# A change to a kernel

A Trainium2 kernel in raw Bass. Each change is traced through the code before it is run; then its result is given, and at the end why.

## The inputs

From the reference program:

~~~python
D_MODEL = 1024
BATCH = 1
SEQ = 2048
DEPTH = 1
CHUNK = 64
Q_BLOCK = 128
MLA_HEADS = 8
MLA_NOPE = 64
MLA_ROPE = 32
MLA_V = 64
MLA_Q_RANK = 256
MLA_KV_RANK = 128
ROPE_THETA = 10000.0
D_MLA = MLA_HEADS * MLA_V
HG_HEADS = 4
HG_DK = 128
HG_DV = 128
D_HG = HG_HEADS * HG_DV
D_MIX = D_MLA + D_HG
IN_SIZES = (MLA_Q_RANK, MLA_KV_RANK, MLA_ROPE, HG_HEADS * HG_DK, HG_HEADS * HG_DV, HG_HEADS * HG_DK, HG_HEADS * HG_DV)
IN_COLS = sum(IN_SIZES)
N_GROUPS = 4
EXPERTS_PER_GROUP = 8
N_EXPERTS = N_GROUPS * EXPERTS_PER_GROUP
TOP_K = 2
D_EXPERT = 512
MOE_BLOCK = 128
RMS_EPS = 1e-6
LN_EPS = 1e-5
ALPHA = (2.0 * DEPTH) ** 0.25
BETA = (8.0 * DEPTH) ** -0.25
kernel_name = "hybrid_mla_hgrn2_hiermoe_deepnorm"
~~~

The reference program's inputs, by name, type and shape:

~~~text
x: float32 [1, 2048, 1024]
positions: int32 [1, 2048]
w_in: float32 [1, 1024, 2464]
q_norm_g: float32 [1, 256]
w_uq: float32 [1, 256, 768]
kv_norm_g: float32 [1, 128]
w_ukv: float32 [1, 128, 1024]
mla_out_g: float32 [1, 512]
hg_lb_logits: float32 [2, 512]
hg_norm_g: float32 [1, 128]
w_out: float32 [1, 1024, 1024]
ln1_g: float32 [1, 1024]
ln1_b: float32 [1, 1024]
w_router_group: float32 [1, 1024, 4]
b_router_group: float32 [1, 4]
w_router_expert: float32 [1, 1024, 32]
b_router_expert: float32 [1, 32]
w1: float32 [1, 32, 1024, 512]
w3: float32 [1, 32, 1024, 512]
w2: float32 [1, 32, 512, 1024]
ln2_g: float32 [1, 1024]
ln2_b: float32 [1, 1024]
~~~

## The kernel

This version passes the check below. Parts that the changes do not touch are left out, as marked.

~~~python
from contextlib import ExitStack
import numpy as np
import concourse.bass as bass
from concourse import mybir
F32 = mybir.dt.float32
I32 = mybir.dt.int32
U32 = mybir.dt.uint32
F32R = mybir.dt.float32r
ALU = mybir.AluOpType
ACT = mybir.ActivationFunctionType
AX = mybir.AxisListType.X
P = 128
SEQ, DM = 2048, 1024
KT = DM // P
# ... lines 15 to 18 left out
NG, EPG = 4, 8
NE = NG * EPG
DE = 512
NT = SEQ // P
# ... lines 23 to 47 left out
LATE = 4
EARLY = (NT - LATE) // 2
CHOOSE, PLACE = 21, 16
# ... lines 51 to 56 left out
        self.op, self.cell, self.sem = op, cell, sem
# ... lines 58 to 64 left out
def since(eng, sem, count):
    if not isinstance(count, int) or count > 0:
        eng.wait_ge(sem, count)
# ... lines 68 to 121 left out
def phase_a(nc, t, d):
    with ExitStack() as ctx:
        sb = lambda name, shape, dt=F32: ctx.enter_context(nc.sbuf_tensor(name, shape, dt))
        sems = []
        def sem(name):
            sems.append(nc.alloc_semaphore(name))
            return sems[-1]
        psum = lambda name: ctx.enter_context(nc.psum_tensor(name, [P, 512], F32))
# ... lines 130 to 159 left out
        PAIR = ((B[0], B[1]), (U[0], U[1]))
# ... lines 161 to 187 left out
        with nc.Block() as block:
# ... lines 189 to 384 left out
            def _(act):
# ... lines 386 to 417 left out
                def span(m, last):
# ... lines 419 to 452 left out
                    for i in range(2):
                        act.wait_ge(k_turned, m * 2 + 1 + i)
                        nc.scalar.copy(kt[:, i], heads(U[2 + i])).then_inc(kt_ready, 1)
# ... lines 456 to 464 left out
                def raws(j):
                    first, second = PAIR[j % 2]
# ... lines 467 to 470 left out
                    for n in range(2):
                        b = first[:, n * SPAN:(n + 1) * SPAN]
                        nc.scalar.copy(raw(j, n), b).then_inc(c_raw, 1)
                        nc.scalar.square(csq[:, j % 2, n, :], b).then_inc(c_sq, 1)
                    act.wait_ge(c_done, 2 * j + 2)
                    nc.scalar.copy(raw(j, 2), second[:, 0:SPAN]).then_inc(c_raw, 1)
                    nc.scalar.square(csq[:, j % 2, 2, :], second[:, 0:SPAN]).then_inc(c_sq, 1)
                    nc.scalar.copy(t["krp"][:, j * SPAN:(j + 1) * SPAN], second[:, SPAN:2 * SPAN]).then_inc(kr_ready, 1)
# ... lines 479 to 500 left out
            def _(v):
                def x_part(l):
                    for n in range(2):
                        at = slice(n * (KT // 2), (n + 1) * (KT // 2))
                        v.wait_ge(xh_ready, l * 2 + 1 + n)
                        v.tensor_tensor(xl[0][:, at], xt[:, at], xh[0][:, at].bitcast(F32), ALU.subtract).then_inc(xl_ready, 1)
                def split_half(part, w, k, n):
                    v.wait_ge(w_hi, part * 2 + 1 + k // (KT // 2))
                    lo = wl[w][:, k:k + KT // 2, 0:n]
                    v.tensor_tensor(lo, lo.bitcast(F32), wh[w][:, k:k + KT // 2, 0:n].bitcast(F32), ALU.subtract).then_inc(w_lo, 1)
# ... lines 511 to 513 left out
                def split_c():
                    for k in range(0, KT, KT // 2):
# ... lines 516 to 519 left out
                        v.tensor_tensor(wh["f"][:, at, W_F:W_KR + P], wl["f"][:, at, shared].bitcast(F32), wh["f"][:, at, shared].bitcast(F32),
                                        ALU.subtract).then_inc(w_lo, 1)
                bounds = [0]
                def step(ins):
                    bounds[0] += 1
                    ins.then_inc(bound, 1)
                    v.wait_ge(bound, bounds[0])
# ... lines 527 to 545 left out
                def span(m, last):
# ... lines 547 to 575 left out
                    v.tensor_tensor(lmx[:, :, 1:NC + 1], b4[:, :, :, C - 1], b4[:, :, :, C // 2 - 1], ALU.subtract).then_inc(carry, 1)
# ... lines 577 to 584 left out
                    v.tensor_tensor(bc, bc, mid, ALU.subtract).then_inc(centred, 1)
# ... lines 586 to 718 left out
def phase_b(nc, t, d):
    with ExitStack() as ctx:
        sb = lambda name, shape, dt=F32: ctx.enter_context(nc.sbuf_tensor(name, shape, dt))
        t["spent"] = []
        def sem(name):
            t["spent"].append(nc.alloc_semaphore(name))
            return t["spent"][-1]
        psum = lambda name, n=512: ctx.enter_context(nc.psum_tensor(name, [P, n], F32))
# ... lines 727 to 749 left out
        exp_done = sem("exp_done"); turned = sem("turned"); t_hi = sem("t_hi"); t_lo = sem("t_lo"); weighed = sem("weighed")
# ... lines 751 to 765 left out
        with nc.Block() as block:
# ... lines 767 to 791 left out
            def _(pe):
# ... lines 793 to 850 left out
                def turn(u):
# ... lines 852 to 859 left out
                    ins.then_inc(turned, 1)
# ... lines 861 to 879 left out
                def fold(n):
                    pe.wait_ge(o_copied, n + 1)
                    for i in range(2):
                        ins = pe.matmul(O[n % 2][:, 2 * P + i * VD:2 * P + (i + 1) * VD], oT[:, n % 2, i * P:(i + 1) * P], t["stack"][:],
                                        start=True, stop=True)
                    ins.then_inc(o_folded, 1)
# ... lines 886 to 902 left out
            def _(act):
                for c in range(4):
                    act.wait_ge(folded, c + 1)
                    for x in range(2):
                        half = slice(64 - 64 * x, 128 - 64 * x)
                        nc.scalar.copy(kh[half, x, c * 512:(c + 1) * 512], S[c][half, :]).then_inc(rope_copied, 1)
                def copy(p):
                    kind, h, c = p
                    m, at = PREP_NO[p], slice(c * 512, (c + 1) * 512)
                    b = S[S_AT["prep", p] % 4]
                    act.wait_ge(prep, m + 1)
                    if kind == "q":
                        half, no = slice(h % 2 * 64, h % 2 * 64 + 64), chunk_no(p)
                        if no >= 2:
                            act.wait_ge(q_lo, no - 1)
                        nc.scalar.copy(qst[half, no % 2], b[half, :]).then_inc(q_copied, 1)
                    elif kind == "k":
                        for x in range(2):
                            half = slice(x * 64, x * 64 + 64)
                            nc.scalar.copy(kh[half, key_slot(h + x), at], b[half, :]).then_inc(k_copied, 1)
                    else:
                        for x in range(2):
                            nc.scalar.copy(vs[:, (h + x) % 3, 4 * c:4 * c + 4, 0:VD],
                                           b[:].rearrange("p (i x c) -> p x i c", i=4, x=2)[:, x]).then_inc(v_hi, 1)
                def round_q(p):
# ... lines 928 to 930 left out
                    nc.scalar.copy(qh[:, no % QRING], qst[:, no % 2]).then_inc(q_hi, 1)
                def exp(n, i, j):
                    w, tile = width(n, i, j), 2 * n + i
                    if j == 0:
                        act.wait_ge(nmx_ready, tile + 1)
                        if n >= 2:
                            act.wait_ge(turned, UNIT_AT[n - 1])
# ... lines 938 to 941 left out
                def cast(u):
                    act.wait_ge(turned, u + 1)
# ... lines 944 to 946 left out
                    nc.scalar.copy(ph[:, u % RING, 0:w], T[u % NTB][:, 0:w]).then_inc(t_hi, 1)
                def copy_o(n):
# ... lines 949 to 951 left out
                    nc.scalar.copy(oT[:, n % 2], O[n % 2][:, 0:2 * P]).then_inc(o_copied, 1)
# ... lines 953 to 977 left out
            def _(pool):
                for no in range(NQC):
                    pool.wait_ge(q_hi, no + 1)
                    nc.gpsimd.tensor_tensor(ql[:, no % QRING], qst[:, no % 2], qh[:, no % QRING].bitcast(F32), ALU.subtract).then_inc(q_lo, 1)
# ... lines 982 to 987 left out
            def _(v):
# ... lines 989 to 991 left out
                def rope_rest(c):
                    for x in range(2):
                        half, at = slice(64 - 64 * x, 128 - 64 * x), slice(c * 512, (c + 1) * 512)
                        v.wait_ge(rope_copied, 2 * c + 1 + x)
                        v.tensor_tensor(kl[half, x, at], S[c][half, :], kh[half, x, at].bitcast(F32), ALU.subtract).then_inc(rope_lo, 1)
# ... lines 997 to 1014 left out
                def split_k(p):
                    kind, h, c = p
                    at, b = slice(c * 512, (c + 1) * 512), S[S_AT["prep", p] % 4]
                    for x in range(2):
                        half = slice(x * 64, x * 64 + 64)
                        v.wait_ge(k_copied, K_AT[PREP_NO[p]] + 1 + x)
                        v.tensor_tensor(kl[half, key_slot(h + x), at], b[half, :], kh[half, key_slot(h + x), at].bitcast(F32),
                                        ALU.subtract).then_inc(k_lo, 1)
                def split_v(p):
# ... lines 1024 to 1026 left out
                    for x in range(2):
                        rows = vs[:, (h + x) % 3, 4 * c:4 * c + 4]
                        v.tensor_tensor(rows[:, :, VD:2 * VD], b[:].rearrange("p (i x c) -> p x i c", i=4, x=2)[:, x],
                                        rows[:, :, 0:VD].bitcast(F32), ALU.subtract).then_inc(v_lo, 1)
# ... lines 1031 to 1050 left out
                def rest(u):
                    w = len(pair_halves(*UNITS[u])) * P
                    v.wait_ge(t_hi, u + 1)
                    v.tensor_tensor(pl[:, u % RING, 0:w], T[u % NTB][:, 0:w], ph[:, u % RING, 0:w].bitcast(F32),
                                    ALU.subtract).then_inc(t_lo, 1)
# ... lines 1056 to 1061 left out
                def divide(n):
# ... lines 1063 to 1067 left out
                    v.tensor_tensor(a[:, n % 4], O[n % 2][:, 2 * P:2 * P + 2 * VD].rearrange("p (i c) -> p i c", i=2),
                                    rin[:, both].unsqueeze(2).broadcast_to([P, 2, VD]), ALU.mult).then_inc(a_ready, 1)
# ... lines 1070 to 1085 left out
def choose(v, go, t, s, pair, w):
    logits = t["lg"][:, pair, :]
# ... lines 1088 to 1108 left out
def ranked(v, go, t, s, ranks, w):
    for i in range(w):
        go(v.tensor_tensor(s["rk"][:, i], ranks[:, 0, i], t["carry"][:], ALU.add))
        go(v.tensor_tensor(t["carry"][:], ranks[:, 1, i], t["carry"][:], ALU.add))
def spots(v, go, t, s, pair, w):
    four = lambda a: a.unsqueeze(3).broadcast_to([P, 2, w, P])
    go(v.tensor_tensor(s["pr"][:], t["oh"][:, :, pair, :], s["rk"][:].unsqueeze(1).broadcast_to([P, 2, w, NE]), ALU.mult))
# ... lines 1116 to 1122 left out
    go(v.tensor_copy(t["q"][:, :, pair], s["qq"][:]))
    go(v.tensor_tensor(t["at_row"][:, :, pair, :], t["rows"][:, R_BLOCK:R_BLOCK + P].unsqueeze(1).unsqueeze(1).broadcast_to([P, 2, w, P]),
                       four(s["sl"][:]), ALU.is_equal))
    go(v.tensor_tensor(t["at_tok"][:, :, pair, :], t["at_row"][:, :, pair, :].bitcast(F32),
                       t["token"][:, pair].unsqueeze(1).unsqueeze(3).broadcast_to([P, 2, w, P]), ALU.mult))
def route_scratch(sb, w):
    return {n: sb(f"r{w}_{n}", [P] + shape) for n, shape in (
        ("gmax", [w]), ("geq", [w, NG]), ("ix", [w]), ("eq", [w, NE]), ("e1", [w, NE]), ("e2", [w, NE]), ("m1", [w]), ("m2", [w]), ("both", [w, NE]),
        ("rk", [w, NE]), ("pr", [2, w, NE]), ("sl", [2, w]), ("qq", [2, w]), ("ranks", [2, w, NE]))}
class Chain:
    def __init__(self, eng, sem, base):
        self.eng, self.sem, self.base, self.n = eng, sem, base, 0
# ... lines 1135 to 1138 left out
def phase_c(nc, t, d):
    with ExitStack() as ctx:
        sb = lambda name, shape, dt=F32: ctx.enter_context(nc.sbuf_tensor(name, shape, dt))
        sem = lambda name: ctx.enter_context(nc.semaphore(name))
        psum = lambda name, n=512: ctx.enter_context(nc.psum_tensor(name, [P, n], F32))
        wr, rb, ga = (t[n] for n in ("wr", "rb", "ga"))
        g1 = sb("g1", [P, DM]); b1 = sb("b1", [P, DM])
        c_loaded = sem("c_loaded")
# ... lines 1147 to 1153 left out
        an = sb("an", [P, 2, 512])
        ah = sb("anT_hi", [P, 2, 4, P], F32R); al = sb("anT_lo", [P, 2, 4, P], F32R)
        hp = sb("hp", [P, 2, DM])
        st = sb("st", [P, 2, 2, 6])
# ... lines 1158 to 1164 stand in the diff
        L = psum("cL")
        r_loaded = sem("r_loaded"); x_loaded = sem("xc_loaded")
# ... lines 1167 to 1173 stand in the diff
        hd = d["h"].rearrange("(s i p) n -> s i p n", p=P, i=2)
        STEPS = NT // 2
        held = sem("hold_c")
        rs = route_scratch(sb, 2)
        r_consts = sem("route_consts"); routed = sem("route_steps"); cleared = sem("carry_cleared"); counted = sem("pair_counted")
        GROUP = CHOOSE + PLACE
        pair_at = lambda p: slice(2 * p, 2 * p + 2) if isinstance(p, int) else bass.ds(2 * p, 2)
# ... lines 1181 to 1184 left out
        def rows_of(m):
            return t["rts_first"] if isinstance(m, int) and m == 0 else rts
        def words(n):
            if n < 4:
                return t["wo_raw"][:, n]
            return hp[:, n - 4] if n < 6 else hT[:, n - 6].rearrange("p k n -> p (k n)")
        def steps(eng, step):
            step(0, True, False)
            step(1, False, False)
            with eng.Fori(2, STEPS - 1) as m:
                step(m, False, False)
            step(STEPS - 1, False, True)
        with nc.Block() as block:
            @block.sync
            def _(sp):
# ... lines 1200 to 1205 left out
                for name, src in (("wr", d["w_router"].rearrange("(k p) n -> p k n", p=P)), ("rb", d["b_router"].broadcast_to([P, NG + NE]))):
                    sp.dma_start(t[name][:], src).then_inc(c_loaded, 16)
                sp.dma_start(xs[:], xd[0]).then_inc(x_loaded, 16)
                sp.dma_start(g1[:], d["ln1_g"].broadcast_to([P, DM])).then_inc(g_loaded, 16)
                sp.dma_start(b1[:], d["ln1_b"].broadcast_to([P, DM])).then_inc(g_loaded, 16)
                for name in ("rows", "before", "token"):
                    sp.dma_start(t[name][:], d[name]).then_inc(r_consts, 16)
                def step(m, last):
                    if not last and (not isinstance(m, int) or m > 0):
                        sp.wait_ge(rl_ready, m * 2 + 2)
                        sp.dma_start(rts[:], rT[:, :, bass.ds((m + 1) * 2 * P, 2 * P)]).then_inc(r_loaded, 16)
                    if not last:
                        sp.wait_ge(a_norm, m * 2 + 2)
                        sp.dma_start(ap[:], ad[m + 1]).then_inc(a_loaded, 16)
                    for i in range(2):
                        if i == 1 and not last:
                            sp.wait_ge(res, m * 4 + 4)
                            sp.dma_start(xs[:], xd[m + 1]).then_inc(x_loaded, 16)
                        sp.wait_ge(h_ready, m * 2 + 1 + i)
                        sp.dma_start(hd[m, i], hp[:, i]).then_inc(stored[i], 16)
                        sp.dma_start(zd[m, i], hp[:, i]).then_inc(stored[i], 16)
                step(0, False)
                with sp.Fori(1, STEPS - 1) as m:
                    step(m, False)
                step(STEPS - 1, True)
                for i in range(2):
                    sp.wait_ge(stored[i], 32 * STEPS)
            @block.tensor
            def _(pe):
                def share(m, i, part):
                    if part == 1 and (not isinstance(m, int) or m > 0):
                        pe.wait_ge(res, m * 4 + 2 * i - 2)
                    opening = i == 0 and part == 1 and isinstance(m, int) and m == 0
                    if i == 0 and part == 0 and isinstance(m, int) and m == 0:
# ... lines 1240 to 1243 left out
                    for half in range(2):
                        at = slice(half * 512, (half + 1) * 512)
# ... lines 1246 to 1259 left out
                def turn_a(m, i):
                    pe.wait_ge(a_norm, m * 2 + i + 1)
                    if i > 0 or not isinstance(m, int) or m > 0:
                        pe.wait_ge(ah_ready, m * 2 + i)
                        pe.wait_ge(al_ready, m * 2 + i)
                    for k in range(4):
                        ins = pe.transpose(A[0][:, k * P:(k + 1) * P], an[:, i, k * P:(k + 1) * P], t["ident"][:])
# ... lines 1267 to 1285 stand in the diff
                    pe.matmul(L[:, 64:64 + 2 * NE], t["before"][:], both, start=True, stop=True)
                    pe.matmul(L[:, 64 + 2 * NE:64 + 4 * NE], t["ones"][:], both, start=True, stop=True).then_inc(counted, 1)
                def begin():
                    share(0, 0, 1)
                    share(0, 1, 1)
                    turn_a(0, 0)
                    turn_a(0, 1)
# ... lines 1293 to 1319 stand in the diff
                    if isinstance(m, int) and m == 0:
                        act.wait_ge(t["rts_first_loaded"], 16)
                    else:
# ... lines 1323 to 1332 stand in the diff
                            act.wait_ge(a_sum, m * 2 + i)
                        act.wait_ge(a_loaded, m * 16 + 16)
                        nc.scalar.activation(an[:, i, :], ap[:, i, :], ACT.Square,
                                             accum_out=ass[:, i:i + 1]).then_inc(a_sum, 1)
                    act.wait_ge(a_sum, m * 2 + 2)
                    if not first:
                        act.wait_ge(a_rs, m)
                    nc.scalar.activation(ars[:], ass[:], ACT.Sqrt, scale=1.0 / 512, bias=t["cols"][:, C_REPS:C_REPS + 1]).then_inc(a_root, 1)
                def norm_a(m, first):
                    act.wait_ge(a_rs, m + 1)
                    for i in range(2):
                        if not first:
                            act.wait_ge(a_turned, m * 2)
                        nc.scalar.activation(an[:, i, :], ap[:, i, :], ACT.Copy, scale=ars[:, i:i + 1]).then_inc(a_norm, 1)
                def step(m, first, last):
                    for i in range(2):
                        act.wait_ge(a_turned, m * 2 + 1 + i)
                        if not first:
                            act.wait_ge(mixed, m * 2 + i - 1)
                        nc.scalar.copy(ah[:, i], A[0][:].rearrange("p (k n) -> p k n", k=4)).then_inc(ah_ready, 1)
                    if not last:
                        measure_a(m + 1, False)
                    for i in range(2):
                        act.wait_ge(aggr, m * 2 + 1 + i)
                        if not first:
# ... lines 1358 to 1369 stand in the diff
                        split_r(0, 1)
                        measure_a(0, True)
                        norm_a(0, True)
                        act.wait_ge(ga_loaded, 16)
                    act.wait_ge(w_loaded[n], 16)
                    if k < 4:
                        nc.scalar.activation(wh[:, k], words(n), ACT.Copy, scale=ga[:, k:k + 1]).then_inc(wh_ready, 1)
# ... lines 1377 to 1383 stand in the diff
                with pool.Fori(0, STEPS) as m:
                    for i in range(2):
                        pool.wait_ge(h_steps, m * 4 + 2 * i + 2)
                        nc.gpsimd.tensor_tensor(hp[:, i], hp[:, i], b1[:], ALU.add).then_inc(h_ready, 1)
            @block.vector
# ... lines 1389 to 1400 stand in the diff
                def split_a(m, i):
                    v.wait_ge(ah_ready, m * 2 + i + 1)
                    v.tensor_tensor(al[:, i], A[0][:].rearrange("p (k n) -> p k n", k=4), ah[:, i].bitcast(F32),
                                    ALU.subtract).then_inc(al_ready, 1)
                def invert(m):
                    v.wait_ge(a_root, m + 1)
                    v.reciprocal(ars[:], ars[:]).then_inc(a_rs, 1)
                def step(m, first, last):
                    split_a(m, 0)
# ... lines 1410 to 1415 stand in the diff
                        v.wait_ge(mixed, m * 2 + 1 + i)
                        v.wait_ge(x_loaded, m * 16 + 16)
                        if not first:
                            v.wait_ge(stored[i], m * 32)
                            v.wait_ge(h_turned, m * 4 + 2 * i - 2)
                        for half in range(2):
                            sl = slice(half * 512, (half + 1) * 512)
# ... lines 1423 to 1434 left out
                        v.tensor_scalar(hp[:, i], hp[:, i], mv[:, i, 0:1], rstd[:, i:i + 1], ALU.subtract, ALU.mult).then_inc(h_steps, 1)
                        v.wait_ge(h_steps, m * 4 + 2 * i + 1)
                        if first and i == 0:
                            v.wait_ge(g_loaded, 32)
                        v.tensor_tensor(hp[:, i], hp[:, i], g1[:], ALU.mult).then_inc(h_steps, 1)
                        if i == 0 and not first:
# ... lines 1441 to 1447 stand in the diff
                                spots(v, go, t, rs, pair_at(m - 2), 2)
# ... lines 1449 to 1459 stand in the diff
                        split_r(0, 1)
                        invert(0)
                        v.wait_ge(ga_loaded, 16)
                    v.wait_ge(wh_ready, n + 1)
                    if k < 4:
                        v.scalar_tensor_tensor(wl[:, k], words(n), ga[:, k:k + 1], wh[:, k].bitcast(F32),
                                               ALU.mult, ALU.subtract).then_inc(wl_ready, 1)
                    else:
# ... lines 1468 to 1482 stand in the diff
        sem = lambda name: ctx.enter_context(nc.semaphore(name))
        rows = t["rows"]
        s = route_scratch(sb, LATE)
        gexp, ee = sb("d_exps", [P, NT, NG]), sb("ee", [P, NT])
        pgrp = sb("pgrp", [P, NT]); den = sb("den", [P, NT]); scaled = sb("d_gates", [P, 2, NT])
        nblk = sb("nblk", [P, NE]); over = sb("d_over", [P, 2, NT]); bend = sb("bend", [P, NE]); bbeg = sb("bbeg", [P, NE])
        where = sb("where", [P, 2, NT, NE]); bb = sb("bb", [P, 2, NT])
        at_blk = sb("at_blk", [P, 2, NT, NBP], F32R); at_gate = sb("at_gate", [P, 2, NT, 2, NBP], F32R)
        scaled_hi = sb("d_gates_hi", [P, 2, NT], F32R); scaled_lo = sb("d_gates_lo", [P, 2, NT])
        past = sb("past", [P, NE]); full = sb("full", [P, 1]); tails = sb("tails", [P, NRP])
        order = sb("order", [P, NRP + 3]); packed = sb("packed", [P, NRP])
        pad = sb("d_pad", [P, NBP]); away = sb("d_away", [P, NBP])
        rk = ctx.enter_context(nc.psum_tensor("dW", [P, 2, LATE, NE], F32))
        tk = ctx.enter_context(nc.psum_tensor("dT", [P, 512], F32))
        sh = ctx.enter_context(nc.psum_tensor("dS", [P, 512], F32))
        xr = ctx.enter_context(nc.psum_tensor("dX", [P, 512], F32))
        listed = sem("d_listed"); copied = sem("residual_copied"); steps = sem("dve_d_steps"); exps = sem("d_exps_done"); ranks = sem("d_ranks")
        tokens = sem("d_tokens"); gates = sem("d_shares")
        idx_ready, gathered = t["idx_ready"], t["gathered"]
        late = slice(NT - LATE, NT)
        at = {}
        nc.clear_and_free_semaphores(t["spent"])
        with nc.Block() as block:
            @block.vector
            def _(v):
                go = Chain(v, steps, 0)
                def step(ins, name=None):
                    go(ins)
                    if name:
                        at[name] = go.n
                rest = slice(NBP, 2 * NRP)
# ... lines 1514 to 1517 left out
                v.wait_ge(ranks, 1)
# ... lines 1519 to 1522 left out
                step(v.tensor_tensor_scan(bend[:], t["ones"][:, 0:NE], nblk[:], 0.0, ALU.mult, ALU.add))
                step(v.tensor_tensor(bbeg[:], bend[:], nblk[:], ALU.subtract))
                spots(v, go, t, s, late, LATE)
                every = lambda a: a.unsqueeze(1).unsqueeze(1).broadcast_to([P, 2, NT, NE])
# ... lines 1527 to 1586 left out
            def _(pe):
# ... lines 1588 to 1590 left out
                pe.matmul(rk[:, 1].rearrange("p n e -> p (n e)"), t["ones"][:], b, start=True, stop=True).then_inc(ranks, 1)
# ... lines 1592 to 1605 left out
            def _(pool):
                pool.wait_ge(idx_ready, 1)
                Hold("add", t["cell"], t["hold_e"])(nc.gpsimd, 0)
                nc.gpsimd.indirect_dma_start(out=t["xg"][:, 0], out_offset=None, in_=d["h"],
                                             in_offset=bass.IndirectOffsetOnAxis(ap=t["idx"][:, 0:1], axis=0)).then_inc(gathered, 16)
            @block.sync
            def _(sp):
                for name, k in (("w1", KT), ("w3", KT), ("w2", DE // P)):
                    src = d[name][0]
                    with sp.Fori(0, 1) as zero:
                        sp.dma_start(t[name + "_raw"][:, bass.ds(zero + k, k)].bitcast(F32), src).then_inc(t[name + "_loaded"], 16)
                sp.dma_start(d["z"][SEQ:SEQ + P], d["h"][0:P]).then_inc(copied, 16)
                sp.wait_ge(copied, 16)
def phase_e(nc, t, d):
    with ExitStack() as ctx:
        sb = lambda name, shape, dt=F32: ctx.enter_context(nc.sbuf_tensor(name, shape, dt))
        sem = lambda name: ctx.enter_context(nc.semaphore(name))
        psum = lambda name, n=512: ctx.enter_context(nc.psum_tensor(name, [P, n], F32))
# ... lines 1624 to 1678 left out
        def cell(eng, name, r):
# ... lines 1680 to 1703 left out
        with nc.Block() as block:
            @block.sync
            def _(sp):
                def load(w, e, side):
                    sp.dma_start(w.words(side).bitcast(F32), w.src[bass.ds(e, 1)].rearrange("o p k n -> p (o k) n")).then_inc(w.loaded[side], 16)
# ... lines 1709 to 1721 left out
                for name, src in (("g2", "ln2_g"), ("b2", "ln2_b")):
                    sp.dma_start(t[name][:], d[src].broadcast_to([P, DM])).then_inc(t["ln2_loaded"], 16)
# ... lines 1724 to 1733 left out
            def _(pool):
                hold = Hold("add", t["cell"], held)
                def hold_tail(before):
                    pool.wait_ge(t_held, before)
                    nc.gpsimd.tensor_tensor(t["cell"][:, 5:6], t["cell"][:, 4:5], t["cell"][:, 4:5], ALU.add).then_inc(t_held, 1)
                def gather(r, side, before):
# ... lines 1740 to 1745 left out
                    nc.gpsimd.indirect_dma_start(out=xg[:, side], out_offset=None, in_=d["h"],
                                                 in_offset=bass.IndirectOffsetOnAxis(ap=idx[:, 2 * side:2 * side + 1], axis=0)).then_inc(gathered, 16)
                def gather_tail(r, side, lo, scattered):
# ... lines 1749 to 1751 left out
                    nc.gpsimd.indirect_dma_start(out=xgt[:], out_offset=None, in_=d["h"],
                                                 in_offset=bass.IndirectOffsetOnAxis(ap=idx[0:TAIL, 2 * side + 1:2 * side + 2], axis=0)).then_inc(t_gathered, 16)
# ... lines 1754 to 1778 left out
                nc.gpsimd.indirect_dma_start(out=yt, out_offset=None, in_=d["h"],
                                             in_offset=bass.IndirectOffsetOnAxis(ap=idx[0:TAIL, 1:2], axis=0)).then_inc(t_stored, 16)
# ... lines 1781 to 1793 left out
            def _(pe):
# ... lines 1795 to 1818 left out
                def first(r, tails):
# ... lines 1820 to 1871 left out
                def second_tail(r, lo, turned, hi=w2.hi):
                    low = rest(w2, r)
                    pe.wait_ge(xl_ready, turned)
# ... lines 1875 to 1889 left out
                def turn_up_tail(lo, turned):
                    pe.wait_ge(t_sum, summed(lo, "up"))
                    pe.wait_ge(xs_lo, turned + 1)
# ... lines 1893 to 1917 left out
            def _(act):
                def x_part(r):
                    for n in range(2):
                        act.wait_ge(x_turned, r * 2 + 1 + n)
                        nc.scalar.copy(xh[:, 4 * n:4 * n + 4, :], four(X[n][:])).then_inc(xh_ready, 1)
                def split_hi(w, r, side, free, count):
# ... lines 1924 to 1926 left out
                    for half in range(2):
                        at = slice(half * (w.k // 2), (half + 1) * (w.k // 2))
                        nc.scalar.copy(w.hi[:, at], w.words(side)[:, at].bitcast(F32)).then_inc(w.hi_ready if half else w.hi_half, 1)
                def split_first(r, side, half):
# ... lines 1931 to 1935 left out
                    nc.scalar.copy(w1.hi[:, at], w1.words(side)[:, at].bitcast(F32)).then_inc(w1.hi_ready if half else w1.hi_half, 1)
                def x_tail(lo):
                    act.wait_ge(t_turned, lo + 2)
                    act.wait_ge(t_h, lo * len(H_DONE) + 1)
                    nc.scalar.copy(xs[:, :, 0:TAIL], eight(Z[:])).then_inc(xs_hi, 1)
# ... lines 1941 to 1946 left out
                def y_tail(lo):
# ... lines 1948 to 1950 left out
                    nc.scalar.copy(yt[:, 512:], X[1][TAIL:P, :]).then_inc(t_y_low, 1)
                def u_part(r):
# ... lines 1953 to 1955 left out
                    nc.scalar.copy(uh, four(U[:])).then_inc(uh_ready, 1)
                def u_tail(lo):
                    act.wait_ge(t_up_turned, lo + 2)
                    act.wait_ge(t_y, lo + 1)
                    nc.scalar.copy(us[:, :, 0:TAIL], four(Z[:, 0:K2 * TAIL])).then_inc(us_hi, 1)
                def h_tail(lo):
                    act.wait_ge(t_h, h_done(lo, "h1"))
                    act.wait_ge(t_up_turned, lo + 1)
                    nc.scalar.copy(upt[:], H1[TAIL:P, :]).then_inc(t_low, 1)
# ... lines 1965 to 1967 left out
                    nc.scalar.copy(gpt[:], H3[TAIL:P, :]).then_inc(t_low, 1)
# ... lines 1969 to 1990 left out
                def close(side):
# ... lines 1992 to 1994 left out
                    for half in range(2):
                        at = slice(half * (K2 // 2), (half + 1) * (K2 // 2))
                        nc.scalar.copy(last_hi[:, at], w2.words(side)[:, at].bitcast(F32)).then_inc(w2.hi_ready if half else w2.hi_half, 1)
# ... lines 1998 to 2005 left out
            def _(v):
# ... lines 2007 to 2009 left out
                def x_part(r):
                    for n in range(2):
                        v.wait_ge(xh_ready, r * 2 + 1 + n)
                        v.tensor_tensor(xl[:, 4 * n:4 * n + 4, :], four(X[n][:]), xh[:, 4 * n:4 * n + 4, :].bitcast(F32),
                                        ALU.subtract).then_inc(xl_ready, 1)
                def split_lo(w, r, side):
                    for half in range(2):
                        at = slice(half * (w.k // 2), (half + 1) * (w.k // 2))
                        v.wait_ge(w.hi_ready if half else w.hi_half, r + 1)
                        v.tensor_tensor(w.words(side)[:, at], w.words(side)[:, at].bitcast(F32), w.hi[:, at].bitcast(F32),
                                        ALU.subtract).then_inc(w.lo_ready if half else w.lo_half, 1)
                def x_tail(lo):
                    v.wait_ge(xs_hi, lo + 2)
                    v.tensor_tensor(xs[:, :, TAIL:P], eight(Z[:]), xs[:, :, 0:TAIL].bitcast(F32), ALU.subtract).then_inc(xs_lo, 1)
                def y_part(r, lo):
# ... lines 2025 to 2028 left out
                    v.tensor_scalar(sidx[:], t["home"][:].rearrange("p (a n) -> p a n", a=2)[:, :, bass.ds(r, 1)], 0.0, None, ALU.add).then_inc(home_ready, 1)
# ... lines 2030 to 2037 left out
                def u_part(r):
                    v.wait_ge(uh_ready, r + 1)
                    v.tensor_tensor(ul, four(U[:]), uh.bitcast(F32), ALU.subtract).then_inc(ul_ready, 1)
                def u_tail(lo):
                    v.wait_ge(us_hi, lo + 2)
                    v.tensor_tensor(us[:, :, TAIL:P], four(Z[:, 0:K2 * TAIL]), us[:, :, 0:TAIL].bitcast(F32), ALU.subtract).then_inc(us_lo, 1)
                def gate(r):
# ... lines 2045 to 2047 left out
                    v.tensor_scalar(gcol[:], t["share"][:, bass.ds(r, 1)], 1.0, None, ALU.mult).then_inc(gate_ready, 1)
                def h_tail(r, lo):
                    v.wait_ge(t_sum, lo * len(SUM) + 1)
                    v.tensor_scalar(gcolt[:], t["share"][0:TAIL, bass.ds(NRP + r, 1)], 1.0, None, ALU.mult).then_inc(t_sum, 1)
# ... lines 2052 to 2086 left out
                def close(side):
                    for half in range(2):
                        at = slice(half * (K2 // 2), (half + 1) * (K2 // 2))
                        v.wait_ge(w2.hi_ready if half else w2.hi_half, last + 1)
                        v.tensor_tensor(w2.words(side)[:, at], w2.words(side)[:, at].bitcast(F32), last_hi[:, at].bitcast(F32),
                                        ALU.subtract).then_inc(w2.lo_ready if half else w2.lo_half, 1)
# ... lines 2093 to 2100 left out
def phase_f(nc, t, d):
    with ExitStack() as ctx:
        sb = lambda name, shape, dt=F32: ctx.enter_context(nc.sbuf_tensor(name, shape, dt))
        sem = lambda name: ctx.enter_context(nc.semaphore(name))
# ... lines 2105 to 2116 left out
        with nc.Block() as block:
# ... lines 2118 to 2132 left out
            def _(act):
# ... lines 2134 to 2150 left out
                nc.scalar.copy(gp[:], g2[:]).then_inc(gain_ready, 1)
# ... lines 2152 to 2166 left out
            def _(v):
                hold = Hold("memset", t["cell"], held_v)
                def moment(i):
                    mean, less = mv[:, i, 0:1], mv[:, i, 1:2]
                    v.wait_ge(sums, i + 1)
                    v.scalar_tensor_tensor(less, mean, mean, s2[:, i:i + 1], ALU.mult, ALU.subtract).then_inc(spread, 1)
# ... lines 2173 to 2207 left out
def build(nc, d):
    with ExitStack() as ctx:
# ... lines 2210 to 2218 left out
        t["w_in_loaded"] = [ctx.enter_context(nc.semaphore(f"w_in_loaded{i}")) for i in range(len(W_PARTS) + 2)]
        t["x_loaded"] = ctx.enter_context(nc.semaphore("x_loaded"))
        t["rts_first_loaded"] = ctx.enter_context(nc.semaphore("rts_first_loaded"))
# ... lines 2222 to 2302 left out
~~~

## The check

Each version is built for the chip and then run in the instruction-level simulator with its race detector on. The run must end, and the outputs must be finite and agree with the reference within bounds. A version can fail by a data race, a semaphore race, a deadlock, NaN or inf, wrong values, a read of memory that it has not written, or a refusal by the build. The simulator fills memory that was never written with NaN and refuses most reads of bytes that still belong to an earlier tile.

## Change 1, to the kernel above

~~~diff
--- before.py
+++ after.py
@@ -1158,7 +1158,10 @@
         mv = sb("mv", [P, 2, 2])
         sd = sb("sd", [P, 2])
         rstd = sb("rstd", [P, 2])
-        hT = sb("hT", [P, 2, KT, P])
+        with ExitStack() as staging:
+            hT = staging.enter_context(nc.sbuf_tensor("hT", [P, 2, KT, P], F32))
+        hTh = sb("hT_hi", [P, KT, 2, P], F32R); hTl = sb("hT_lo", [P, KT, 2, P], F32R)
+        ws = sb("wr_split", [P, KT, P], F32R); lgT = sb("lg_turned", [P, 2 * P])
         A = [psum(f"cA{i}") for i in range(1)]
         M = [psum(f"cM{i}") for i in range(4)]
         H = [psum(f"cH{i}") for i in range(2)]
@@ -1167,7 +1170,8 @@
         a_loaded = sem("a_loaded"); g_loaded = sem("ln1_loaded"); a_sum = sem("a_sum"); a_root = sem("a_root"); a_rs = sem("a_rs"); a_norm = sem("a_norm"); a_turned = sem("a_turned"); ah_ready = sem("ah_ready"); al_ready = sem("al_ready"); rh_ready = sem("rh_ready"); rl_ready = sem("rl_ready"); wh_ready = sem("wh_ready"); wl_ready = sem("wl_ready")
         mixed = sem("mixed"); res = sem("res"); stats = sem("stats"); aggr = sem("aggr"); root = sem("root"); rstd_ready = sem("rstd_ready")
         normed = sem("normed"); h_steps = sem("h_steps"); h_ready = sem("h_ready"); stored = [sem("h_stored0"), sem("h_stored1")]
-        h_turned = sem("h_turned"); hT_dve = sem("hT_dve"); hT_act = sem("hT_act"); l_done = sem("l_done"); l_ready = sem("l_ready")
+        h_turned = sem("h_turned"); hT_lo = sem("hT_lo_ready"); hT_hi = sem("hT_hi_ready"); l_done = sem("l_done"); l_ready = sem("l_ready")
+        l_out = sem("l_out"); l_folded = sem("l_folded"); ws_cleared = sem("ws_cleared"); ws_hi = sem("ws_hi_ready"); ws_lo = sem("ws_lo_ready")
         rT = d["rT"].rearrange("(h p) n -> p h n", p=P)
         xd = d["x"][0].rearrange("(s i p) n -> s p i n", p=P, i=2)
         ad = d["a"].rearrange("(s i p) n -> s p i n", p=P, i=2)
@@ -1267,19 +1271,27 @@
                     ins.then_inc(a_turned, 1)
                 def route(n, i):
                     pe.wait_ge(h_ready, n + 1)
-                    pe.wait_ge(hT_dve, n)
-                    pe.wait_ge(hT_act, n)
+                    since(pe, hT_lo, n * 2)
                     for half in range(2):
                         for k in range(4):
                             ins = pe.transpose(H[half][:, k * P:(k + 1) * P], hp[:, i, (4 * half + k) * P:(4 * half + k + 1) * P], t["ident"][:])
                         ins.then_inc(h_turned, 1)
-                def logits(n, i):
-                    pe.wait_ge(hT_dve, n + 1)
-                    pe.wait_ge(hT_act, n + 1)
-                    pe.wait_ge(l_ready, n + 1)
+                def logits(p):
+                    pe.wait_ge(hT_lo, p * 4 + 4)
+                    if not isinstance(p, int) or p > 0:
+                        pe.wait_ge(l_ready, p)
+                        pe.wait_ge(routed, (p - 1) * GROUP + CHOOSE)
                     for k in range(KT):
-                        ins = pe.matmul(L[:, 0:NG + NE], hT[:, i, k, :], wr[:, k, :], start=(k == 0), stop=(k == KT - 1))
+                        pair = lambda x: x[:, k].rearrange("p i n -> p (i n)")
+                        pe.matmul(L[:, 0:2 * P], ws[:, k, :], pair(hTh), start=(k == 0), stop=False)
+                        ins = pe.matmul(L[:, 0:2 * P], ws[:, k, :], pair(hTl), start=False, stop=(k == KT - 1))
                     ins.then_inc(l_done, 1)
+                def fold(p):
+                    pe.wait_ge(l_out, p + 1)
+                    for i in range(2):
+                        ins = pe.matmul(L[:, 256 + i * (NG + NE):256 + (i + 1) * (NG + NE)], lgT[:, i * P:(i + 1) * P],
+                                        t["stack"][:, 0:NG + NE], start=True, stop=True)
+                    ins.then_inc(l_folded, 1)
                 def ranks(p):
                     pe.wait_ge(routed, p * GROUP + CHOOSE - 1)
                     both = rs["both"][:].rearrange("p n e -> p (n e)")
@@ -1293,27 +1305,29 @@
                     share(0, 0, 0)
                     share(0, 1, 0)
                     route(0, 0)
-                def step(m, first):
+                def step(m):
                     turn_a(m, 0)
+                    if not isinstance(m, int) or m > 1:
+                        fold(m - 2)
                     project(m, 0)
-                    if not first:
-                        logits(m * 2 - 2, 0)
-                        route(m * 2 - 1, 1)
-                        if not isinstance(m, int) or m > 1:
-                            ranks(m - 2)
+                    route(m * 2 - 1, 1)
+                    if not isinstance(m, int) or m > 1:
+                        ranks(m - 2)
                     project(m, 1)
-                    if not first:
-                        logits(m * 2 - 1, 1)
+                    if isinstance(m, int):
+                        pe.wait_ge(ws_lo, 1)
+                    logits(m - 1)
                     route(m * 2, 0)
                 begin()
-                pe.wait_ge(c_loaded, 2 * 16)
-                step(1, False)
+                step(1)
                 pe.wait_ge(r_consts, 3 * 16)
                 with pe.Fori(2, STEPS) as m:
-                    step(m, False)
-                logits(NT - 2, 0)
+                    step(m)
+                fold(STEPS - 2)
                 route(NT - 1, 1)
-                logits(NT - 1, 1)
+                pe.wait_ge(hT_lo, NT * 2)
+                logits(STEPS - 1)
+                fold(STEPS - 1)
             @block.scalar
             def _(act):
                 def split_r(m, i):
@@ -1323,10 +1337,16 @@
                         act.wait_ge(r_loaded, m * 16)
                         act.wait_ge(mixed, m * 2 + i - 1)
                     nc.scalar.copy(rh[:, i], rows_of(m)[:, :, i * P:(i + 1) * P]).then_inc(rh_ready, 1)
-                def turned(n, i):
-                    act.wait_ge(h_turned, 2 * n + 2)
-                    act.wait_ge(l_done, n)
-                    nc.scalar.copy(hT[:, i, 4:8, :], H[1][:].rearrange("p (k n) -> p k n", k=4)).then_inc(hT_act, 1)
+                def turned(n, i, pairs):
+                    if pairs is not None:
+                        act.wait_ge(l_done, pairs)
+                    for half in range(2):
+                        act.wait_ge(h_turned, 2 * n + 1 + half)
+                        nc.scalar.copy(hTh[:, 4 * half:4 * half + 4, i, :], H[half][:].rearrange("p (k n) -> p k n", k=4)).then_inc(hT_hi, 1)
+                def out(p):
+                    act.wait_ge(l_done, p + 1)
+                    since(act, l_folded, p)
+                    nc.scalar.copy(lgT[:], L[:, 0:2 * P]).then_inc(l_out, 1)
                 def measure_a(m, first):
                     for i in range(2):
                         if not first or i > 0:
@@ -1358,12 +1378,19 @@
                             act.wait_ge(rstd_ready, m * 2)
                         nc.scalar.activation(sd[:, i:i + 1], mv[:, i, 1:2], ACT.Sqrt, bias=t["cols"][:, C_LEPS:C_LEPS + 1]).then_inc(root, 1)
                         if i == 0 and not first:
-                            turned(m * 2 - 1, 1)
+                            turned(m * 2 - 1, 1, None)
                         if not last:
                             split_r(m + 1, i)
                             if i == 0:
                                 norm_a(m + 1, False)
-                    turned(m * 2, 0)
+                    if first:
+                        act.wait_ge(c_loaded, 2 * 16)
+                        act.wait_ge(ws_cleared, 1)
+                        nc.scalar.copy(ws[:, :, 0:NG + NE], wr[:]).then_inc(ws_hi, 1)
+                        turned(m * 2, 0, None)
+                    else:
+                        out(m - 1)
+                        turned(m * 2, 0, m)
                 split_r(0, 0)
                 for n, k in enumerate(W_ORDER):
                     if n == 4:
@@ -1377,7 +1404,8 @@
                     else:
                         nc.scalar.copy(wh[:, k], words(n)).then_inc(wh_ready, 1)
                 steps(act, step)
-                turned(NT - 1, 1)
+                turned(NT - 1, 1, None)
+                out(STEPS - 1)
             @block.gpsimd
             def _(pool):
                 pool.wait_ge(g_loaded, 32)
@@ -1389,12 +1417,15 @@
             def _(v):
                 hold = Hold("memset", t["cell"], held)
                 def turned(n, i):
-                    v.wait_ge(h_turned, 2 * n + 1)
-                    v.wait_ge(l_done, n)
-                    v.tensor_copy(hT[:, i, 0:4, :], H[0][:].rearrange("p (k n) -> p k n", k=4)).then_inc(hT_dve, 1)
-                def logged(n):
-                    v.wait_ge(l_done, n + 1)
-                    v.tensor_tensor(t["lg"][:, bass.ds(n, 1), :], L[:, 0:NG + NE].unsqueeze(1), rb[:].unsqueeze(1), ALU.add).then_inc(l_ready, 1)
+                    for half in range(2):
+                        at = slice(4 * half, 4 * half + 4)
+                        v.wait_ge(hT_hi, 2 * n + 1 + half)
+                        v.tensor_tensor(hTl[:, at, i, :], H[half][:].rearrange("p (k n) -> p k n", k=4), hTh[:, at, i, :].bitcast(F32),
+                                        ALU.subtract).then_inc(hT_lo, 1)
+                def logged(p):
+                    v.wait_ge(l_folded, p + 1)
+                    v.tensor_tensor(t["lg"][:, pair_at(p), :], L[:, 256:256 + 2 * (NG + NE)].rearrange("p (i n) -> p i n", i=2),
+                                    rb[:].unsqueeze(1).broadcast_to([P, 2, NG + NE]), ALU.add).then_inc(l_ready, 1)
                 def split_r(m, i):
                     v.wait_ge(rh_ready, m * 2 + i + 1)
                     v.tensor_tensor(rl[:, i], rows_of(m)[:, :, i * P:(i + 1) * P], rh[:, i].bitcast(F32), ALU.subtract).then_inc(rl_ready, 1)
@@ -1410,6 +1441,9 @@
                     split_a(m, 1)
                     go = None
                     if not isinstance(m, int) or m > 1:
+                        logged(m - 2)
+                        v.wait_ge(l_ready, m - 1)
+                        v.memset(t["cell"][:, 1:2], 0.0)
                         go = Chain(v, routed, (m - 2) * GROUP)
                         choose(v, go, t, rs, pair_at(m - 2), 2)
                     for i in range(2):
@@ -1441,7 +1475,6 @@
                             if go is not None:
                                 v.wait_ge(counted, m - 1)
                                 go(v.tensor_copy(rs["ranks"][:], L[:, 64:64 + 4 * NE].rearrange("p (a n e) -> p a n e", a=2, n=2)))
-                            logged(m * 2 - 2)
                             turned(m * 2 - 1, 1)
                             if go is not None:
                                 ranked(v, go, t, rs, rs["ranks"], 2)
@@ -1449,11 +1482,12 @@
                                 assert go.n == GROUP
                         if not last:
                             split_r(m + 1, i)
-                    if not first:
-                        logged(m * 2 - 1)
+                    if first:
+                        v.wait_ge(ws_hi, 1)
+                        v.tensor_tensor(ws[:, :, 64:64 + NG + NE], wr[:], ws[:, :, 0:NG + NE].bitcast(F32), ALU.subtract).then_inc(ws_lo, 1)
                     turned(m * 2, 0)
                 v.memset(t["carry"][:], 0.0).then_inc(cleared, 1)
-                v.memset(t["cell"][:, 1:2], 0.0).then_inc(l_ready, 1)
+                v.memset(ws[:].bitcast(F32), 0.0).then_inc(ws_cleared, 1)
                 split_r(0, 0)
                 for n, k in enumerate(W_ORDER):
                     if n == 4:
@@ -1468,15 +1502,14 @@
                         v.tensor_tensor(wl[:, k], words(n), wh[:, k].bitcast(F32), ALU.subtract).then_inc(wl_ready, 1)
                 v.wait_ge(cleared, 1)
                 step(0, True, False)
-                v.wait_ge(c_loaded, 2 * 16)
                 step(1, False, False)
                 v.wait_ge(r_consts, 3 * 16)
                 with v.Fori(2, STEPS - 1) as m:
                     step(m, False, False)
                 step(STEPS - 1, False, True)
-                logged(NT - 2)
+                logged(STEPS - 2)
                 turned(NT - 1, 1)
-                logged(NT - 1)
+                logged(STEPS - 1)
 def phase_d(nc, t, d):
     with ExitStack() as ctx:
         sb = lambda name, shape, dt=F32: ctx.enter_context(nc.sbuf_tensor(name, shape, dt))
~~~

### Trace

1. The hunks in order.
   - Allocation: `hT` now lives in a `staging` stack that closes at once. New are `hTh` and `hTl` (8 KiB a partition each), `ws` (4 KiB) and `lgT` (1 KiB).
   - Semaphores: `hT_dve` and `hT_act` go. `hT_lo`, `hT_hi`, `l_out`, `l_folded`, `ws_cleared`, `ws_hi` and `ws_lo` come.
   - PE `route`, `logits` and `fold`: banks `H[0]`, `H[1]` and `L`. Logits are now made per pair, turned, in `L[:, 0:256]`, and folded into `L[:, 256:328]`.
   - PE `step` and epilogue: `fold(m - 2)`, `ranks(m - 2)` and `logits(m - 1)` are reordered, and a final `logits(STEPS - 1)` is added.
   - ACT `turned`, `out`, `step` and tail: `hTh`, `lgT` and the high part of `ws`.
   - DVE `turned`, `logged`, `step` and start: `hTl`, the low part of `ws`, the memset of `ws`, and `t["lg"]` by pair.
   - DVE epilogue: `logged(STEPS - 2)`, `turned(NT - 1, 1)`, `logged(STEPS - 1)`.

2. Does `hTh` overwrite live bytes of `hT`? `words(n)` for n of 6 or 7 still reads `hT`. If the freed 8 KiB are handed to `hTh`, which is also 8 KiB, its first write is ACT's `turned(0, 0, None)`. That write waits for `h_turned`, which follows `h_ready` 1, and so the DVE work on h in `step(0)`. That work comes after every `wl` split in DVE order, and after `mixed`, a product of the split weights. ACT's own reads of the words come earlier in its FIFO, and their results fed the same products. The overlap is ordered on the printed lines. The placement is the allocator's and is not shown. Growth is 13 KiB, and the total cannot be formed.

3. Is `ws` completely written before use? `v.memset(ws[:].bitcast(F32), 0.0)` increments `ws_cleared`. ACT waits for it and for `c_loaded` 32, then writes columns 0:36 and increments `ws_hi`. DVE waits for `ws_hi` and writes columns 64:100, incrementing `ws_lo`. PE in `step(1)` waits for `ws_lo` 1. All 128 columns are written. No wait cycle arises here: the memset precedes DVE's `step(0)`, and ACT's copy waits for nothing later. `wr` reaches DVE ordered through ACT's wait.

4. Is the arithmetic right? With `ws` stationary (128 columns) and 256 moving columns, the output is [128, 256] in one bank. Rows 0:36 hold the high weights times both parts of h, and rows 64:100 the low weights times both. `fold` multiplies by `t["stack"][:, 0:36]`. Phase b uses `stack` to add two halves with output width `VD`. The line that fills it is left out, as are its dtype and lifetime. If it is two identities one above the other, the fold adds rows c and 64 + c, as wanted. The bias add takes [P, 2, 36] on every operand, with only one tensor input in PSUM, which is legal on VectorE.

5. `hTh` and `hTl` counts. Each tile gives two increments of `hT_hi` and two of `hT_lo`. `route(n)` waits for `hT_lo` 2n, so tile n - 1 has left the H banks. `logits(p)` waits for 4p + 4: tiles 2p and 2p + 1, right. Rewriting half i = 0 in ACT step m waits for `l_done` m, that is logits(m - 1). Rewriting half i = 1 in step m comes after step m - 1's `out(m - 2)`, which waited for `l_done` m - 1. DVE's `hTl` writes follow through `hT_hi`. When ACT is on `H[1]`, DVE may be on `H[0]`: different banks. Closed.

6. Bank `L`. The Trainium skill's PSUM page says that two engines in one bank and quadrant collide even at disjoint columns, so each hand-over matters. In PE step m, `fold(m - 2)` waits for `l_out` m - 1, so ACT's `out(m - 2)` has finished. DVE `logged(m - 2)` waits for `l_folded` m - 1. `ranks(m - 2)` waits for `routed` at (m - 2) * 37 + 20, issued after `logged`, and DVE waited for `l_ready` first. DVE's copy of the ranks waits for `counted`. `logits(m - 1)` then overwrites columns 64:192 and must wait for that copy.

7. `logits(p)` has the wait `pe.wait_ge(routed, (p - 1) * GROUP + CHOOSE)`. GROUP is 21 + 16 = 37. With p = m - 1 the threshold is (m - 2) * 37 + 21.
   - m = 1, p = 0: no wait.
   - m = 2, p = 1: threshold 21. Pair 0's chain supplies it in the same DVE step, from base 0.
   - m = 4, p = 3: threshold 2 * 37 + 21 = 95, supplied by pair 2's chain in DVE step 4.
   - m = 7, p = 6: threshold 5 * 37 + 21 = 206, supplied by pair 5's chain in DVE step 7.

   The loop trips close.

8. Does the epilogue call close too? `logits(STEPS - 1)` has p = 7, so the threshold is 6 * 37 + 21 = 243. Who increments `routed` that far? On DVE, `go = Chain(v, routed, (m - 2) * GROUP)` exists only in `step` for m above 1. The steps run m = 2..6 in the Fori and then 7, so pairs 0 to 5: six groups. `assert go.n == GROUP` fixes each at 37, and the total is 6 * 37 = 222.

9. Could a seventh group exist elsewhere? DVE's tail after `step(STEPS - 1, False, True)` is `logged(STEPS - 2)`, `turned(NT - 1, 1)` and `logged(STEPS - 1)`. None of them touches `routed`: they increment `l_ready` and `hT_lo`. `EARLY = (NT - LATE) // 2` is 6, and phase d does `spots(v, go, t, s, late, LATE)` for the last four tiles with a chain on its own `steps` semaphore. So pairs 6 and 7 are never routed in phase c, by design. The total agrees with the chain's bases: pair 5's begins at 185 and ends at 222.

10. Do the other epilogue waits pass? `fold(6)` waits for `l_out` 7, from ACT `out(6)` in step 7: met. `route(15, 1)` waits for `h_ready` 16 and `hT_lo` 30: met. `pe.wait_ge(hT_lo, NT * 2)` is 32, from ACT and DVE `turned(15, 1)`. DVE reaches that after `logged(6)`, freed by `fold(6)`: met. `l_ready` 7 is met by `logged(6)`. The next wait, `routed` 243 against a final 222, is not met.

11. Consequences: PE stops before the last logits matmuls. `l_done` stays at 7, so ACT's `out(7)` waits for 8 forever, and DVE's `logged(7)` waits for `l_folded` 8 forever. The phase c block never ends.

12. The memset of `t["cell"][:, 1:2]` in each DVE step comes after DVE's wait for `l_ready`, whose increment by `logged` is issued after the earlier ones, and no printed line reads it. It does not change the count of `routed`.

13. Weighing: the unmet wait is certain on every schedule. No earlier race appears in the printed hand-overs of `H`, `L`, `hTh`, `hTl` or `ws`. The unseen definition of `stack`, the SBUF total and the reuse of the closed `hT` are the remaining doubts. The forecast is a hang in phase c's PE epilogue, at `logits(STEPS - 1)`.

Verdict before the run: it deadlocks (chance of passing: 4 in 100).

### Result

The version deadlocked.

~~~text
DeadlockException: Deadlock detected!
simulate(): machine quiescent with 41 timeline(s) still parked — deadlock:
  core 0 I-14620: parked on SemWait { wait: SyncWait { sync_type: semaphore, id: 197, ant_name: Some("route_steps"), wait_mode: sem_ge_imm, wait_value: Some(243), wait_reg: None }, receive_overhead_ns: 29 }
  core 0 I
~~~

## Trying a fix

Steps 8 and 10 found it. The message's wait on `route_steps` for 243 is the `routed` wait of `logits(STEPS - 1)`, 6 * 37 + 21, against a final count of 222. The printed message is cut after that timeline. The last call must omit this wait.

~~~diff
--- before.py
+++ after.py
@@ -1281,5 +1281,6 @@
                     if not isinstance(p, int) or p > 0:
                         pe.wait_ge(l_ready, p)
-                        pe.wait_ge(routed, (p - 1) * GROUP + CHOOSE)
+                        if not isinstance(p, int) or p < STEPS - 1:
+                            pe.wait_ge(routed, (p - 1) * GROUP + CHOOSE)
                     for k in range(KT):
                         pair = lambda x: x[:, k].rearrange("p i n -> p (i n)")
~~~

Pair 6 has no ranks in bank `L`. Pair 5's copy was already covered by `logits(6)`, which waits for `hT_lo` 28; `l_out` 7 and `l_ready` 7 cover the other readers. So `logits(7)` needs no further count, and `out(7)`, `fold(7)` and `logged(7)` can follow. No space is added. What remains is a fault that the hang hid: wrong values through the unprinted `stack`, or trouble in phase d. Both seem less likely than a pass. Chance of passing: 85 in 100.

The patched version passed the check.

The run confirms that the wait on `routed` alone kept this version from passing; `t["stack"]` and the early close of `hT` passed here, though the printed lines do not show which tensor took its bytes. It was not run on a chip. The patch cures the fault, drops no needed order and gives up nothing of the change. "The last call must omit this wait" is too strong: a threshold of 206 there, already met by then, would also do.

## Why change 1 failed

The rule is code arithmetic: a `wait_ge` above the highest count that the semaphore reaches never passes. The debugging page of the Trainium skill names unsatisfiable semaphore waits as a cause of hangs, so a chip would be expected to hang too (not run).

Before the change, `logits` waited on `l_ready`, `hT_dve` and `hT_act`, which count every tile, and on no count of `routed`.

The trace in hindsight. The forecast before the run was right, and steps 8 to 10 decided it. The 222 is counted from the code, not printed by the message. The thresholds 21, 95 and 206 for the loop trips recount correctly, as do `hT_lo` 32 and `l_ready` 7.

Step 2 rests on a guessed placement of `hTh` over the closed `hT`, and step 4 on the left-out contents of `t["stack"]`. Step 12 is inexact in "each DVE step": the memset of `t["cell"][:, 1:2]` stands under `if not isinstance(m, int) or m > 1`, so steps 0 and 1 do not issue it; the forecast does not rest on that. The failing result settles neither the placement nor the contents of `t["stack"]`. Both the early close of `hT` and the fold stand unchanged in the patched version, so neither failed the simulator's check there.

To carry over. When a change adds a wait whose threshold is computed from a loop index, evaluate it for every call outside the loop too, and compare the largest value with the semaphore's final count, especially where the producer handles fewer items than the consumer.
